# A change to a kernel

A Trainium2 kernel in raw Bass. Each change is traced through the code before it is run; then its result is given, and at the end why.

## The inputs

From the reference program:

~~~python
D_MODEL = 1024
BATCH = 1
SEQ = 512
DEPTH = 1
SSM_HEADS = 16
SSM_HEAD_DIM = 64
SSM_WIDTH = SSM_HEADS * SSM_HEAD_DIM
SSM_GROUPS = 2
SSM_STATE = 128
CONV_WIDTH = 4
CHUNK = 128
CONV_DIM = SSM_WIDTH + 2 * SSM_GROUPS * SSM_STATE
ATT_HEADS = 16
ATT_HEAD_DIM = 64
ATT_WIDTH = ATT_HEADS * ATT_HEAD_DIM
Q_BLOCK = 128
MIX_WIDTH = SSM_WIDTH + ATT_WIDTH
D_FF = 4 * D_MODEL
SPLITS = [SSM_WIDTH,
          SSM_WIDTH + CONV_DIM,
          SSM_WIDTH + CONV_DIM + SSM_HEADS,
          SSM_WIDTH + CONV_DIM + SSM_HEADS + ATT_WIDTH,
          SSM_WIDTH + CONV_DIM + SSM_HEADS + 2 * ATT_WIDTH,
          SSM_WIDTH + CONV_DIM + SSM_HEADS + 3 * ATT_WIDTH]
IN_COLS = SPLITS[-1] + ATT_HEADS
DEEPNORM_ALPHA = (2.0 * DEPTH) ** 0.25
DEEPNORM_BETA = (8.0 * DEPTH) ** -0.25
LN_EPS = 1e-5
RMS_EPS = 1e-5
HEAD_DIM = 64
N_Q_HEADS = 8
N_KV_HEADS = 2
Q_REP = N_Q_HEADS // N_KV_HEADS
ATTN_WIDTH = N_Q_HEADS * HEAD_DIM
KV_WIDTH = N_KV_HEADS * HEAD_DIM
WINDOW = 128
def setup_inputs(seed=0):
    out = dict(first_inputs(seed))
    for name, value in second_inputs(seed + 1).items():
        if name != "x":
            out[name + "_2"] = value
    return out
def setup_inputs(seed=0):
    import zlib
    import numpy as np
    out = dict(_drawn_inputs(seed))
    spreads = {}
    factors = {'conv_b': 6.241,
     'ln1_b': 2.981,
     'ln2_b': 3.117,
     'b_in_2': 3.012,
     'sinks_2': 50.595,
     'ln_v_g_2': 5.92,
     'ln_v_b_2': 25.869,
     'b_spatial_2': 4.199,
     'b_router_2': 3.664,
     'b_gate_2': 8.0,
     'b_up_2': 8.0,
     'b_down_2': 6.376,
     'ln2_b_2': 2.851,
     'b_out_2': 2.905}
    for name, (base, spread) in spreads.items():
        noise = np.random.default_rng([zlib.crc32(name.encode()), seed]).standard_normal(out[name].shape)
        drawn = base * np.exp(spread * noise) if base else spread * noise
        out[name] = __import__('jax').numpy.asarray(drawn.astype(out[name].dtype))
    for name, factor in factors.items():
        out[name] = (out[name] * factor).astype(out[name].dtype)
    return out
~~~

## The kernel

This version passes the check below. Parts that the changes do not touch are left out, as marked.

~~~python
from contextlib import ExitStack
import concourse.bass as bass
from concourse import mybir
F32 = mybir.dt.float32
BF16 = mybir.dt.bfloat16
I32 = mybir.dt.int32
U32 = mybir.dt.uint32
ALU = mybir.AluOpType
ACT = mybir.ActivationFunctionType
AX_X = mybir.AxisListType.X
P = 128
D = 1024
S = 512
T = S // P
KB = D // P
HALF = 512
SSM_HEADS = 16
HEAD = 64
CONV_DIM = 1536
CONV_W = 4
XB = CONV_DIM // P
ATT_HEADS = 16
D_FF = 4096
FG = D_FF // D
Q_HEADS = 8
WIN_COLS = 5664
C_Z, C_XBC, C_DT, C_Q, C_F = 0, 1024, 2560, 2576, 5648
ALPHA = 2.0 ** 0.25
EPS = 1e-5
NEG = -1e30
EXPERTS = 32
FIXED = 2
PERIOD = 5
LONG_FIRST = (0, 2, 1, 3, 4)
GATE_TURN = (0, 1, 2, 0, 2)
TOP_K = 4
CAP = 64
# ... lines 38 to 43 stand in the diff
    pass
def rows_of(w, r0, nb, c0, nc_):
    return w[r0:r0 + nb * P, c0:c0 + nc_].rearrange("(k p) n -> p k n", p=P)
def plan_weights(A):
    w_ada, w_in, w_out = A["w_ada"][0], A["w_in"][0], A["w_out"][0]
    plan = []
    for q in range(4):
        plan.append((("ada1", q), 2048, [(0, 2 * 2048, rows_of(w_ada, 2 * q * P, 2, 0, 2048))]))
    cols = [("xbc", 0), ("xbc", 1), ("xbc", 2), ("z", 0), ("z", 1)]
    gates = 0
    for kind, n in cols:
        c0 = (C_XBC if kind == "xbc" else C_Z) + HALF * n
        plan.append(((kind, n), HALF, [(0, KB * HALF, rows_of(w_in, 0, KB, c0, HALF))]))
        for _ in range(2 if gates < KB else 0):
            plan.append((("ada2", gates), 4096, [(0, 4096, rows_of(w_ada, gates * P, 1, 2048, 4096))]))
            gates += 1
    for j in range(ATT_HEADS // 2):
        plan.append((("qkv", j), P, [(m * KB * P, KB * P, rows_of(w_in, 0, KB, C_Q + m * D + j * P, P))
                                     for m in range(3)]))
    for q in range(4):
        plan.append((("out", q), D, [(0, SLOT, rows_of(w_out, q * HALF, 4, 0, D))]))
    for g, kind in ((g, kind) for g in range(FG) for kind in range(2)):
        for h in range(2 if kind == 0 else 0):
            plan.append((("up", g, h), HALF, [(0, SLOT, rows_of(A["w_ff_in"][0], 0, KB, g * D + h * HALF, HALF))]))
        for h in range(2 if kind == 1 else 0):
            plan.append((("down", g, h), D, [(0, SLOT, rows_of(A["w_ff_out"][0], g * D + h * HALF, 4, 0, D))]))
    w2 = A["w_in_2"][0]
    plan.append((("q2",), HALF, [(0, SLOT, rows_of(w2, 0, KB, 0, HALF))]))
    plan.append((("kv2",), 2 * P, [(0, KB * 2 * P, rows_of(w2, 0, KB, HALF, 2 * P))]))
    plan.append((("g2",), HALF, [(0, SLOT, rows_of(w2, 0, KB, 1280, HALF))]))
    plan.append((("u2",), HALF, [(0, SLOT, rows_of(w2, 0, KB, 768, HALF))]))
    for q in range(2):
        plan.append((("out2", q), D, [(0, SLOT, rows_of(A["w_out_2"][0], q * HALF, 4, 0, D))]))
    return plan
class Weights:
    def __init__(self, nc, ctx, A):
        self.plan = plan_weights(A)
        self.index = {c[0]: n for n, c in enumerate(self.plan)}
        self.ring = ctx.enter_context(nc.sbuf_tensor("weight_ring", [P, RING * SLOT], F32))
        self.landed = [ctx.enter_context(nc.semaphore(f"weights_landed{i}")) for i in range(RING)]
        self.used = ctx.enter_context(nc.semaphore("weights_used"))
        self.weighed = ctx.enter_context(nc.semaphore("gate_rows_weighed"))
        self.weighed2 = ctx.enter_context(nc.semaphore("gate_rows_weighed_pool"))
        self.value, count = [], [0] * RING
        for n, (_, _, parts) in enumerate(self.plan):
            count[n % RING] += 16 * len(parts)
            self.value.append(count[n % RING])
# ... lines 91 to 123 left out
    def step(ins):
        count[0] += 1
        ins.then_inc(sem, 1)
        eng.wait_ge(sem, count[0])
# ... lines 128 to 135 left out
def stage_prepare(nc, A, G):
    with ExitStack() as ctx:
        def sb(name, shape, dt=F32):
            return ctx.enter_context(nc.sbuf_tensor(name, shape, dt))
# ... lines 140 to 152 left out
        ps = G.ps
# ... lines 154 to 263 left out
        def _(dve):
# ... lines 265 to 272 left out
            for m in range(2):
                nc.vector.scalar_tensor_tensor(out=mod_col[:, KB * m:KB * m + KB].rearrange("p (j s) -> p j s", s=4),
                                               in0=turned[:, 2 * m:2 * m + 2, :], scalar=float(m),
# ... lines 276 to 283 left out
def stage_streams(nc, A, G):
    with ExitStack() as ctx:
        def sb(name, shape, dt=F32):
            return ctx.enter_context(nc.sbuf_tensor(name, shape, dt))
        sem = G.sem
        ps = G.ps
        PAD = CONV_W - 1
        raw = sb("conv_in", [P, 3, PAD + S])
        acc = sb("conv_acc", [P, 2, S])
# ... lines 293 to 300 left out
        rows = sb("sum_rows", [48, S])
# ... lines 302 to 304 left out
        part = sb("dtf_parts", [P, S])
# ... lines 306 to 317 left out
        G.stream_read, G.silu_done, G.gates_read, G.mod2_ok = f_read, acc_free, g_all, gstep
# ... lines 319 to 449 left out
        def _(dve):
# ... lines 451 to 489 left out
            for n in range(XB):
# ... lines 491 to 495 left out
                cstep(nc.vector.tensor_scalar(a, raw[:, n % 3, 0:S], w[:, 0, n:n + 1], None, ALU.mult))
                for i in range(1, CONV_W):
                    m = nc.vector.scalar_tensor_tensor(out=a, in0=raw[:, n % 3, i:i + S], scalar=w[:, i, n:n + 1],
# ... lines 499 to 518 left out
            for m in range(2):
                j0 = 2 - 2 * m
                nc.vector.scalar_tensor_tensor(out=G.mod2[:, KB * m:KB * m + KB].rearrange("p (j s) -> p j s", s=4),
                                               in0=turned[:, j0:j0 + 2, :], scalar=float(m),
# ... lines 523 to 525 left out
class Norm:
    def __init__(self, nc, ctx, G, name, gain, shift, rows=None):
        def sem(x):
            return G.sem(f"{name}_{x}")
        self.nc, self.G, self.gain, self.shift = nc, G, gain, shift
        self.u_ok, self.var_ok, self.root_ok = sem("u_ok"), sem("var_ok"), sem("root_ok")
        self.normed, self.step, self.gain_in = sem("normed"), sem("step"), sem("gain_in")
        self.gained, self.ready = sem("gained"), sem("ready")
        self.stats = ctx.enter_context(nc.sbuf_tensor(f"{name}_stats", [P, T, 2, 6], F32))
        self.mv = ctx.enter_context(nc.sbuf_tensor(f"{name}_mv", [P, T, 4], F32))
        self.gb = rows
        if rows is None:
            self.gb = ctx.enter_context(nc.sbuf_tensor(f"{name}_gb", [P, 2, D], F32))
# ... lines 539 to 543 left out
        nc, X = self.nc, self.G.X
# ... lines 545 to 555 left out
        nc, X = self.nc, self.G.X
# ... lines 557 to 561 left out
        nc, X = self.nc, self.G.X
# ... lines 563 to 568 left out
class OutProjection:
# ... lines 570 to 573 left out
    def __init__(self, nc, ctx, A, G):
        def sem(x):
            return G.sem(x)
        self.nc, self.A, self.G = nc, A, G
# ... lines 578 to 587 left out
        self.rr = ctx.enter_context(nc.sbuf_tensor("rms", [P, 2, T], F32))
# ... lines 589 to 591 left out
        G = self.G
# ... lines 593 to 599 left out
        G = self.G
# ... lines 601 to 624 left out
        nc, G, ln = self.nc, self.G, self.ln
# ... lines 626 to 640 left out
        G = self.G
# ... lines 642 to 660 left out
        G = self.G
# ... lines 662 to 669 left out
        nc, G = self.nc, self.G
# ... lines 671 to 700 left out
        nc, G, ln = self.nc, self.G, self.ln
# ... lines 702 to 742 left out
def stage_mixer(nc, A, G):
# ... lines 744 to 747 left out
    with ExitStack() as ctx:
        def sb(name, shape, dt=F32):
            return ctx.enter_context(nc.sbuf_tensor(name, shape, dt))
        sem = G.sem
        ps = G.ps
        B_PROJ, B_LOG, B_TR, B_X, B_Y, B_PV = 0, 2, 4, 5, 6, 7
        qT = sb("qT", [P, 2, S])
        kT = sb("kT", [P, 2, S])
        vv = sb("v_tok", [P, 2, T, P])
        nb = sb("key_bias", [P, 2, S])
        lg = sb("probs", [P, 4, S])
# ... lines 759 to 772 left out
        G.out = out
        block = G.block
        @block.sync
        def _(sp):
# ... lines 777 to 779 left out
            for j in range(PAIRS):
# ... lines 781 to 788 left out
                sp.dma_start(nb[:], G.sums_dram[16 + 2 * j:18 + 2 * j, :].unsqueeze(0)
                             .to_broadcast([P, 2, S])).then_inc(nb_in, 16)
# ... lines 791 to 1187 left out
def stage_ffn(nc, A, G):
    with ExitStack() as ctx:
        def sb(name, shape, dt=F32):
            return ctx.enter_context(nc.sbuf_tensor(name, shape, dt))
        sem = G.sem
        ps = G.ps
        aT = sb("hidden_T", [P, KB, S])
        sums = sb("token_half_sums", [P, 2, 3, 4, S // 2])
# ... lines 1196 to 1208 left out
        def x_operand(f, name):
            if name[0] == "S" and name != "S3":
# ... lines 1211 to 1229 left out
        def _(sp):
# ... lines 1231 to 1233 left out
            sp.wait_ge(G.y_zeroed, 16 * (-(-(LIST - EXPERTS) * CAP // P)))
# ... lines 1235 to 1239 left out
        def _(act):
            act.wait_ge(zeros_ok, 1)
            for r in range(EXPERTS * CAP, LIST * CAP, P):
                n = min(P, LIST * CAP - r)
# ... lines 1244 to 1480 left out
def stage_second(nc, A, G):
    NB = 2 * T
    with ExitStack() as ctx:
        def sb(name, shape, dt=F32):
            return ctx.enter_context(nc.sbuf_tensor(name, shape, dt))
        sem = G.sem
        ps = G.ps
        qT = sb("q2T", [P, 4, S])
        kT = sb("k2T", [P, S])
# ... lines 1490 to 1493 left out
        mixT = sb("mix2T", [P, KB, S])
# ... lines 1495 to 1518 left out
        def _(sp):
# ... lines 1520 to 1532 left out
            for t in range(T):
                sp.wait_ge(ln.ready, t + 1)
                for half in range(2):
                    sp.dma_start(G.h_dram[2 * t * P:2 * (t + 1) * P, :].rearrange("(p a) (n j) -> p a n j", a=2, n=2)[:, half],
# ... lines 1537 to 1715 left out
                m.then_inc(q["sgT_done"], 1)
            pe.wait_ge(q["sgT_ok"], 4)
            for h in range(2):
                G.W.wait(pe, ("out2", h))
            def out(t):
                if t >= 2:
                    pe.wait_ge(q["y_read"], t - 1)
                for h in range(2):
                    for k in range(KB):
                        w = G.W.view(("out2", k // 4))
                        m = nc.tensor.matmul(ps[:, 2 * (t % 2) + h, :], mixT[:, k, t * P:(t + 1) * P],
                                             w[:, k % 4, h * HALF:(h + 1) * HALF], start=(k == 0), stop=(k == KB - 1))
                m.then_inc(q["y_done"], 1)
            def turn_x(t):
                pe.wait_ge(ln.ready, t + 1)
                if t:
                    pe.wait_ge(q["h_ok"], 2 * t)
                for k in range(KB):
                    m = nc.tensor.transpose(ps[:, 4 + k // 4, (k % 4) * P:(k % 4 + 1) * P], G.X[:, t, k * P:(k + 1) * P],
                                            G.ident[:])
                m.then_inc(q["turned"], 1)
            def router(t):
                pe.wait_ge(q["h_ok"], 2 * (t + 1))
                if t >= 2:
                    pe.wait_ge(q["rl_read"], t - 1)
                for k in range(KB):
                    m = nc.tensor.matmul(ps[:, 6 + t % 2, 0:EXPERTS], G.hT[:, k, t * P:(t + 1) * P], G.w_router[:, k, :],
                                         start=(k == 0), stop=(k == KB - 1))
                m.then_inc(q["rl_done"], 1)
            out(0)
            out(1)
            turn_x(0)
            out(2)
            pe.wait_ge(G.router_in, 32)
            router(0)
            turn_x(1)
            out(3)
            router(1)
            turn_x(2)
            router(2)
            turn_x(3)
            router(3)
        @block.vector
        def _(dve):
            table = chain(dve, q["table_ok"])
            dve.wait_ge(q["iota_ok"], 3 + PERIOD)
# ... lines 1762 to 1768 stand in the diff
            for j in range(4):
                dve.wait_ge(q["fm_done"], j + 1)
                nc.vector.tensor_scalar(qT[:, j, :], ps[:, j, :], G.pcol[:, R_B2 + j:R_B2 + j + 1], HEAD ** -0.5,
                                        ALU.add, ALU.mult).then_inc(q["q_ok"], 1)
                if j == 1:
                    dve.wait_ge(q["params"], 16 * 7)
                    for t in range(T):
                        nc.vector.scalar_tensor_tensor(out=G.X[:, t, :], in0=G.X[:, t, :], scalar=ALPHA, in1=b_out[:],
                                                       op0=ALU.mult, op1=ALU.add).then_inc(q["pre_ok"], 1)
            dve.wait_ge(q["fm_done"], 5)
            nc.vector.tensor_scalar(kT[:], ps[:, 4, :], G.pcol[:, R_B2 + 4:R_B2 + 5], None, ALU.add).then_inc(q["k_ok"], 1)
            dve.wait_ge(q["fm_done"], 6)
            dve.wait_ge(q["params"], 16 * 7)
            nc.vector.tensor_tensor(vt[:], ps[:, 5, :].rearrange("p (t n) -> p t n", n=P), bc_mid(tb[:, 0:P], T),
                                    ALU.add).then_inc(q["v_ok"], 1)
            def softmax(n):
                blk, kv = n // 2, n % 2
                lo = 0 if blk else P
                sink = sinks[:, 4 * kv:4 * kv + 4]
                step = lambda ins: sm(ins)
                dve.wait_ge(q["lg_done"], n + 1)
                if n == 0:
                    dve.wait_ge(window_ok, 2)
                if n >= 2:
                    dve.wait_ge(q["pt_done"], n - 1)
                for h in range(4):
                    x = nc.vector.tensor_tensor_reduce(
                        out=pr[:, n % 2, h, lo:], in0=ps[:, 2 + h // 2, (h % 2) * 256 + lo:(h % 2) * 256 + 256],
                        in1=window[:, lo:], scale=1.0, scalar=-3.0e38, op0=ALU.add, op1=ALU.max,
                        accum_out=st[:, 0, h:h + 1])
                x.then_inc(lg_read, 1)
                dve.wait_ge(lg_read, n + 1)
                step(nc.vector.tensor_tensor(st[:, 0, :], st[:, 0, :], sink, ALU.max))
                step(nc.vector.tensor_tensor(st[:, 3, :], sink, st[:, 0, :], ALU.subtract))
                nc.vector.tensor_scalar(st[:, 1, :], st[:, 0, :], -1.0, None, ALU.mult).then_inc(q["neg_ok"], 1)
            def inverse(n):
                dve.wait_ge(q["esink_ok"], n + 1)
                dve.wait_ge(q["exp_ok"], n + 1)
                sm(nc.vector.tensor_tensor(st[:, 4, :], st[:, 2, :], st[:, 3, :], ALU.add))
                nc.vector.reciprocal(st[:, 5, :], st[:, 4, :]).then_inc(q["rinv_ok"], 1)
            g3 = g[:].rearrange("p t (a n) -> p (t a) n", n=HEAD)
            gx3 = gx[:].rearrange("p t (a n) -> p (t a) n", n=HEAD)
            step = chain(dve, q["gstep"])
            def spatial_weights():
                dve.wait_ge(q["wt_done"], 1)
                for h in range(2):
# ... lines 1815 to 1910 left out
def stage_route(nc, A, G):
    TK = T * TOP_K
    E = EXPERTS
    ctx = G.stage
    def sb(name, shape, dt=F32):
        return ctx.enter_context(nc.sbuf_tensor(name, shape, dt))
    sem = G.sem
    ps = G.ps
    X = G.experts
    top, idx, neg = G.top, G.top_at, G.neg_top
    iota, rank, steps, tok, tok2, place = G.iota, G.rank, G.steps, G.tok, G.tok2, G.place
    idxf = sb("choice_expert", [P, T, TOP_K])
    ex = sb("gate_exp", [P, T, TOP_K])
    gsum = sb("gate_sum", [P, 2, T])
    oh = sb("choice_onehot", [P, TK, E])
    pick = sb("picked", [P, TK, E])
    mem = sb("members", [P, T, E])
    cmpn = sb("count_steps", [P, E, MOST - 1])
    sel = sb("choice_position", [P, TK])
    cmpp = sb("position_steps", [P, TK, MOST - 1])
    over = sb("over", [P, TK])
    sl = sb("choice_slot", [P, TK])
    col = sb("choice_col", [P, TK])
    rowf = sb("choice_rowf", [P, TK])
    kept, final = sb("choice_kept_back", [P, TK]), sb("final_slot", [P, 1])
    colhot = sb("col_onehot", [P, TK, P])
    slothot = sb("slot_token_gate", [P, TK, 2, LIST])
    G.late_tiles = [colhot[:, 4 * n:4 * n + 4, :].rearrange("p a s -> p (a s)") for n in range(4)]
    G.late_tiles += [slothot[:, 4 * n:4 * n + 4].rearrange("p a b s -> p (a b s)") for n in range(4)]
    nrow = sb("slots_row", [P, E])
    key = sb("order_key", [E, E])
    sq = sb("order_square", [E, E])
    n_col, k_col, r_col, p_col, u_col = (sb(x, [E, 1]) for x in (
        "slots_col", "key_col", "rank_col", "place_col", "upto_col"))
    M = X.place_onehot
    diag = sb("place_diag", [E, E])
    tab = sb("upto_and_order", [E, 2, E])
    before = sb("slots_before", [E, E])
    Z = sb("slot_places", [E, LIST])
    upto = sb("upto_row", [P, 2, E])
    sef = sb("slot_expertf", [P, LIST])
    new = sb("slot_new", [P, LIST])
    names = "step exp_ok mem_ok cnt_done hot_ok hot_used list_done".split()
    q = {x: sem("rt_" + x) for x in names}
    share = sb("gate_matrix", [P, T, E])
    place_list_ok = G.place_list_ok = sem("rt_token_place_ok")
    place_ok, tab_ok, before_ok, Z_ok, hop, list_ok, ids_ok = (sem("rt_" + x) for x in (
        "place_ok", "tab_ok", "before_ok", "slot_places_ok", "hop", "list_ok", "ids_ok"))
    G.list_ok = list_ok
    share_ok, share_turned, tables_ok = (sem("rt_" + x) for x in ("share_ok", "share_turned", "gate_matrix_T_ok"))
    G.share_T_ok = tables_ok
    G.bias_sum = sem("rt_bias_sum")
    block = G.block
    @block.sync
    def _(sp):
        sp.dma_start(X.b_down[:], A["b_down_2"][0]).then_inc(X.down_rows_in, 16)
        X.prefetch(sp)
    @block.gpsimd
    def _(pool):
        pool.wait_ge(G.h_out, 32 * T)
# ... lines 1971 to 1977 stand in the diff
        for m, name in enumerate(("b_gate_2", "b_up_2")):
            act.dma_start(X.b_rows[:, m, :], A[name][0]).then_inc(X.rows_in[m], 16)
        for t in range(T):
            nc.scalar.activation(ex[:, t, :], top[:, t, 0:TOP_K], ACT.Exp, bias=neg[:, t:t + 1],
                                 accum_out=gsum[:, 0, t:t + 1]).then_inc(q["exp_ok"], 1)
        act.wait_ge(share_turned, 1)
        nc.scalar.copy(X.share_T[:], ps[0:E, 5, :]).then_inc(tables_ok, 1)
        act.wait_ge(tables_ok, 1)
    @block.tensor
    def _(pe):
        pe.wait_ge(q["mem_ok"], 1)
        for t in range(T):
            m = nc.tensor.matmul(ps[:, 2, 0:E], G.ones[:], mem[:, t, :], start=(t == 0), stop=(t == T - 1))
        m.then_inc(q["cnt_done"], 1)
        for t in range(T):
            for b in range(t):
                nc.tensor.matmul(ps[:, 1, t * E:(t + 1) * E], G.ones[:], mem[:, b, :], start=(b == 0), stop=False)
            m = nc.tensor.matmul(ps[:, 1, t * E:(t + 1) * E], G.strict[:], mem[:, t, :], start=(t == 0), stop=True)
        m.then_inc(q["cnt_done"], 1)
        pe.wait_ge(share_ok, 1)
        for t in range(T):
            x = nc.tensor.transpose(ps[0:E, 5, t * P:(t + 1) * P], share[:, t, :], G.ident[:])
        x.then_inc(share_turned, 1)
        one = G.ones[0:E, :]
        pe.wait_ge(place_ok, 1)
        nc.tensor.matmul(ps[:, 6, 0:E], one, diag[:], start=True, stop=True).then_inc(hop, 1)
        pe.wait_ge(tab_ok, 1)
        nc.tensor.matmul(ps[:, 7, 0:2 * E], one, tab[:].rearrange("p a e -> p (a e)"), start=True, stop=True)
        nc.tensor.matmul(ps[0:E, 7, 2 * E:2 * E + 1], tab[:, 0, :], G.ones[0:E, 0:1], start=True, stop=True)\
            .then_inc(hop, 1)
        pe.wait_ge(before_ok, 1)
        nc.tensor.matmul(ps[:, 6, 2 * E:3 * E], one, before[:], start=True, stop=True).then_inc(hop, 1)
        pe.wait_ge(Z_ok, 1)
        nc.tensor.matmul(ps[:, 7, 4 * E:4 * E + LIST], one, Z[:], start=True, stop=True).then_inc(hop, 1)
        pe.wait_ge(tables_ok, 1)
        pe.wait_ge(X.down_rows_in, 16)
        X.bias_product(ps, 0, 4).then_inc(G.bias_sum, 1)
        X.bias_product(ps, 1, 0).then_inc(G.bias_sum, 1)
        for c in range(TK):
            pe.wait_ge(q["hot_ok"], c // 8 + 1)
            x = nc.tensor.matmul(ps[:, 3, 0:2 * LIST], colhot[:, c, :],
                                 slothot[:, c].rearrange("p a s -> p (a s)"), start=(c == 0), stop=(c == TK - 1))
        x.then_inc(q["list_done"], 1)
        X.turn_bias(pe, ps, 0)
# ... lines 2022 to 2028 stand in the diff
        nc.vector.tensor_reduce(mem[:], oh[:].rearrange("p (t k) e -> p t e k", k=TOP_K), AX_X, ALU.add)\
            .then_inc(q["mem_ok"], 1)
        dve.wait_ge(q["exp_ok"], T)
        step(nc.vector.reciprocal(gsum[:, 1, :], gsum[:, 0, :]))
        step(nc.vector.tensor_tensor(G.gates[:], ex[:], bc_last(gsum[:, 1, :], TOP_K), ALU.mult))
        step(nc.vector.tensor_tensor(pick[:], oh[:], bc_last(G.gates[:].rearrange("p t k -> p (t k)"), E), ALU.mult))
        nc.vector.tensor_reduce(share[:], pick[:].rearrange("p (t k) e -> p t e k", k=TOP_K), AX_X, ALU.add)\
            .then_inc(share_ok, 1)
        dve.wait_ge(q["cnt_done"], 1)
        step(nc.vector.tensor_tensor(cmpn[:], bc_last(ps[:, 2, 0:E], MOST - 1), bc_mid(steps[:], E), ALU.is_gt))
        step(nc.vector.tensor_reduce(nrow[:], cmpn[:], AX_X, ALU.add))
        step(nc.vector.tensor_scalar(nrow[:], nrow[:], 1.0, None, ALU.add))
        eye, numbers, own = G.ident[0:E, 0:E], iota[0:E, 0:E], tok[0:E, 0:1]
        nc.vector.scalar_tensor_tensor(out=key[:], in0=nrow[0:E, :], scalar=float(E), in1=numbers, op0=ALU.mult,
                                       op1=ALU.subtract)
        step(nc.vector.tensor_tensor(sq[:], nrow[0:E, :], eye, ALU.mult))
        nc.vector.tensor_scalar(key[:, 0:FIXED], numbers[:, 0:FIXED], -1.0, None, ALU.mult)
        step(nc.vector.tensor_reduce(n_col[:], sq[:], AX_X, ALU.add))
        step(nc.vector.tensor_tensor(sq[:], key[:], eye, ALU.mult))
        step(nc.vector.tensor_reduce(k_col[:], sq[:], AX_X, ALU.add))
        step(nc.vector.tensor_scalar(sq[:], key[:], k_col[:, 0:1], None, ALU.is_gt))
        step(nc.vector.tensor_reduce(r_col[:], sq[:], AX_X, ALU.add))
        step(nc.vector.tensor_scalar(M[:], place[:], r_col[:, 0:1], None, ALU.is_equal))
        step(nc.vector.tensor_tensor(sq[:], M[:], numbers, ALU.mult))
        step(nc.vector.tensor_reduce(p_col[:], sq[:], AX_X, ALU.add))
        nc.vector.tensor_scalar(diag[:], eye, p_col[:, 0:1], None, ALU.mult).then_inc(place_ok, 1)
        nc.vector.tensor_scalar(tab[:, 0, :], numbers, p_col[:, 0:1], n_col[:, 0:1], ALU.is_ge, ALU.mult)
        nc.vector.tensor_scalar(tab[:, 1, :], M[:], own, None, ALU.mult).then_inc(tab_ok, 1)
        dve.wait_ge(q["cnt_done"], 2)
        oh4 = oh[:].rearrange("p (t k) e -> p t k e", k=TOP_K)
        pick4 = pick[:].rearrange("p (t k) e -> p t k e", k=TOP_K)
        for t in range(T):
            x = nc.vector.tensor_tensor(pick4[:, t], oh4[:, t], bc_mid(ps[:, 1, t * E:(t + 1) * E], TOP_K), ALU.mult)
        dve.wait_ge(hop, 1)
        nc.vector.tensor_scalar(before[:], ps[0:E, 6, 0:E], p_col[:, 0:1], n_col[:, 0:1], ALU.is_gt, ALU.mult)\
            .then_inc(before_ok, 1)
        step(x)
        step(nc.vector.tensor_reduce(sel[:], pick[:], AX_X, ALU.add))
        dve.wait_ge(hop, 2)
        nc.vector.tensor_copy(upto[:], ps[:, 7, 0:2 * E].rearrange("p (a e) -> p a e", e=E))
        step(nc.vector.tensor_copy(u_col[:], ps[0:E, 7, 2 * E:2 * E + 1]))
        nc.vector.tensor_scalar(Z[:], iota[0:E, 0:LIST], u_col[:, 0:1], None, ALU.is_ge).then_inc(Z_ok, 1)
        step(nc.vector.tensor_tensor(cmpp[:], bc_last(sel[:], MOST - 1), bc_mid(steps[:], TK), ALU.is_ge))
        step(nc.vector.tensor_reduce(over[:], cmpp[:], AX_X, ALU.add))
        nc.vector.scalar_tensor_tensor(out=col[:], in0=over[:], scalar=-float(CAP), in1=sel[:], op0=ALU.mult, op1=ALU.add)
        dve.wait_ge(hop, 3)
        step(nc.vector.tensor_tensor(pick[:], oh[:], bc_mid(ps[:, 6, 2 * E:3 * E], TK), ALU.mult))
        step(nc.vector.tensor_reduce(sl[:], pick[:], AX_X, ALU.add))
        step(nc.vector.tensor_tensor(sl[:], sl[:], over[:], ALU.add))
        choice_gates = G.gates[:].rearrange("p t k -> p (t k)")
        for h in range(2):
            at = slice(8 * h, 8 * h + 8)
            nc.vector.tensor_tensor(colhot[:, at, :], bc_mid(rank[:], 8), bc_last(col[:, at], P), ALU.is_equal)
            step(nc.vector.tensor_tensor(slothot[:, at, 0, :], bc_mid(iota[:, 0:LIST], 8), bc_last(sl[:, at], LIST),
                                         ALU.is_equal))
            step(nc.vector.tensor_tensor(slothot[:, at, 1, :], slothot[:, at, 0, :], bc_last(choice_gates[:, at], LIST),
                                         ALU.mult))
            x = slothot[:, at, 0, :].rearrange("p (t k) s -> p t k s", k=TOP_K)
            for t in range(2):
                y = nc.vector.tensor_scalar(x[:, t], x[:, t], tok2[:, 2 * h + t:2 * h + t + 1], None, ALU.mult)
            y.then_inc(q["hot_ok"], 1)
        nc.vector.scalar_tensor_tensor(out=rowf[:], in0=sl[:], scalar=float(CAP), in1=col[:], op0=ALU.mult, op1=ALU.add)
        step(nc.vector.tensor_scalar(final[:], upto[:, 0, E - 1:E], -2.0, None, ALU.add))
        step(nc.vector.tensor_scalar(kept[:], sl[:], final[:, 0:1], float(2 * LIST * CAP), ALU.is_ge, ALU.mult))
        step(nc.vector.tensor_tensor(rowf[:], rowf[:], kept[:], ALU.add))
        nc.vector.tensor_scalar(G.choice_row[:], rowf[:], float(MAX_SLOTS * CAP), None, ALU.min)
        for m in range(2):
            nc.vector.tensor_scalar(G.last_slot[:, m:m + 1], upto[:, 0, E - 1:E], -1.0 - m, None, ALU.add)
        nc.vector.tensor_copy(G.end_slot[:], upto[:, 0, :])
        nc.vector.tensor_copy(G.order[:], upto[:, 1, :])
        dve.wait_ge(hop, 4)
        step(nc.vector.tensor_scalar(sef[:], ps[:, 7, 4 * E:4 * E + LIST], float(E - 1), None, ALU.min))
        nc.vector.tensor_scalar(G.slot_bias[:], sef[:], 2.0 * KB, None, ALU.mult)
        nc.vector.tensor_scalar(G.slot_need[:], sef[:], 16.0, 16.0, ALU.mult, ALU.add)
        step(nc.vector.tensor_tensor(new[:, 1:], sef[:, 1:], sef[:, 0:LIST - 1], ALU.subtract))
# ... lines 2104 to 2114 stand in the diff
    return half.rearrange("p (n k) -> p k n", k=2)[:, j % 2, :]
class Experts:
    MATS = 3
    PARTS = 4
    B_BIAS = 2
    def __init__(self, nc, ctx, A, G):
        self.nc, self.A = nc, A
        self.ring = ctx.enter_context(nc.sbuf_tensor("expert_ring", [P, self.MATS + 1, KB, D], F32))
        self.bias_T = ctx.enter_context(nc.sbuf_tensor("expert_bias_T", [P, EXPERTS * 2 * KB], F32))
        self.b_down = ctx.enter_context(nc.sbuf_tensor("b_down_rows", [EXPERTS, D], F32))
        self.place_onehot = ctx.enter_context(nc.sbuf_tensor("place_onehot", [EXPERTS, EXPERTS], F32))
# ... lines 2126 to 2131 stand in the diff
        self.landed = [[ctx.enter_context(nc.semaphore(f"expert_landed{m}_{c}")) for c in range(self.PARTS)]
                       for m in range(self.MATS)]
    def load(self, sp, m, c, e, place=None):
        w = self.A[("w_gate_2", "w_up_2", "w_down_2")[m]][0]
        k0, nk = c * KB // self.PARTS, KB // self.PARTS
        if m < 2:
            src = w[bass.ds(e, 1), :, :].rearrange("a (p k) n -> p (a k) n", k=KB)[:, k0:k0 + nk, :]
        else:
            src = w[bass.ds(e, 1), k0 * P:(k0 + nk) * P, :].rearrange("a (p k) n -> p (a k) n", p=P)
        sp.dma_start(self.ring[:, m if place is None else place, k0:k0 + nk, :], src).then_inc(self.landed[m][c], 16)
    def bias_product(self, ps, t, b):
        for h in range(2):
            x = self.nc.tensor.matmul(ps[:, b + h, :], self.share_T[:, t * P:(t + 1) * P],
                                      self.b_down[:, h * HALF:(h + 1) * HALF], start=True, stop=True)
        return x
    def turn_bias(self, pe, ps, m):
        pe.wait_ge(self.rows_in[m], 16)
        for k in range(KB):
            rows = paired_rows(self.b_rows[:, m, (k % 2) * HALF:(k % 2 + 1) * HALF], k // 2)
            x = self.nc.tensor.matmul(ps[:, self.B_BIAS, (m * KB + k) * EXPERTS:(m * KB + k + 1) * EXPERTS],
                                      rows, self.place_onehot[:], start=True, stop=True)
        return x
    def prefetch(self, sp):
        for m in range(self.MATS):
            for c in range(self.PARTS):
                self.load(sp, m, c, 0)
def stage_experts(nc, A, G):
    X = G.experts
    PARTS = X.PARTS
    ctx = G.stage
    def sb(name, shape, dt=F32):
        return ctx.enter_context(nc.sbuf_tensor(name, shape, dt))
    sem = G.sem
    ps = G.ps
    xg, ids = X.xg, X.ids
    xTg = sb("slot_xT_gate", [P, KB, CAP])
    x_now = G.hT[:, 2, :].rearrange("p (k c) -> p k c", c=CAP)
    gate_tok, up_tok, y = G.late_tiles[0:3]
    gt, up, sg = (x.rearrange("p (k c) -> p k c", c=CAP) for x in G.late_tiles[3:6])
    hT = G.late_tiles[6].rearrange("p (j n) -> p j n", n=P)
    xTu = G.late_tiles[7].rearrange("p (k c) -> p k c", c=CAP)
    tick = sb("tick", [1, 4])
    names = ("tick_ok ids_ok x_turned xg_ok xu_ok g_copied u_copied g_turned u_turned g_biased g_clamped sg_ok gated "
             "u_biased u_clamped hT_ok bias_added "
             "y_ok stored bias_turned bias_ok gain_in var_ok root_ok centred scaled step out_done").split()
    q = {x: sem("ex_" + x) for x in names}
    held = sem("ex_held")
# ... lines 2179 to 2197 left out
    block = G.block
    def loop(eng, body, ending=None):
        last = eng.value_load(G.last_slot[0:1, 0:1], min_val=EXPERTS - 1, max_val=MAX_SLOTS - 1)
        body(1, True)
        with eng.Fori(2, last + 1 if ending is None else last) as i:
            body(i, False)
        if ending:
            ending(last)
        return last
    def need(eng, i):
        src = G.slot_need[0:1, i:i + 1] if isinstance(i, int) else G.slot_need[0:1, bass.ds(i, 1)]
        return eng.value_load(src, min_val=16, max_val=16 * EXPERTS)
    @block.sync
    def _(sp):
        for c in range(PARTS):
            sp.wait_ge(X.landed[0][c], 16)
            X.load(sp, 0, c, 1, X.MATS)
        sp.wait_ge(G.list_ok, 1)
        for p in range(1, EXPERTS):
            end = sp.value_load(G.end_slot[0:1, p - 1:p], min_val=p, max_val=MAX_SLOTS)
            e = sp.value_load(G.order[0:1, p:p + 1], min_val=0, max_val=EXPERTS - 1)
            turns = [1, 2]
            if p + 1 < EXPERTS:
                following = sp.value_load(G.order[0:1, p + 1:p + 2], min_val=0, max_val=EXPERTS - 1)
                turns.insert(GATE_TURN[p % PERIOD], 0)
            for m in turns:
                for c in range(PARTS):
                    if m == 0:
                        sp.wait_ge(moved[c], end)
                        X.load(sp, 0, c, following, X.MATS)
                    else:
                        sp.wait_ge(used[m][c], end)
                        X.load(sp, m, c, e)
        for a, name in enumerate(("ln2_g_2", "ln2_b_2")):
            sp.dma_start(gain_shift[:, a, :], A[name][0:1, :].to_broadcast([P, D])).then_inc(q["gain_in"], 16)
        for t in range(T):
            sp.wait_ge(q["scaled"], t + 1)
            sp.dma_start(A["out"][0, t * P:(t + 1) * P, :], G.X[:, t, :]).then_inc(q["out_done"], 16)
        sp.wait_ge(q["out_done"], 16 * T)
    @block.gpsimd
    def _(pool):
        def hold(i):
            if not (isinstance(i, int) and i == 0):
                pool.wait_ge(held, i)
            nc.gpsimd.tensor_tensor(tick[:, 1:2], tick[:, 0:1], tick[:, 0:1], ALU.add).then_inc(held, 1)
        def gather(i):
            at = slice(i, i + 1) if isinstance(i, int) else bass.ds(i, 1)
# ... lines 2245 to 2251 stand in the diff
            gather(i + 1)
        nc.gpsimd.memset(tick[:, 0:2], 0.0).then_inc(q["tick_ok"], 1)
        pool.wait_ge(q["tick_ok"], 1)
        nc.gpsimd.memset(tick[:, 2:3], 0.0).then_inc(held, 1)
        nc.gpsimd.memset(tick[:, 3:4], 0.0).then_inc(q["ids_ok"], 1)
        pool.wait_ge(q["x_turned"], 1)
        gather(1)
        last = loop(pool, body)
        before = pool.value_load(G.last_slot[0:1, 1:2], min_val=EXPERTS - 2, max_val=MAX_SLOTS - 2)
        pool.wait_ge(G.xg_in, last * 16 + 32)
        for c in range(PARTS):
            pool.wait_ge(moved[c], last)
        pool.wait_ge(G.y_out, before * 32)
        nc.gpsimd.tensor_tensor(tick[:, 2:3], tick[:, 0:1], tick[:, 0:1], ALU.add).then_inc(q["stored"], 1)
        pool.wait_ge(q["stored"], 1)
        for n in range(T * TOP_K):
            if n == KB:
                pool.wait_ge(q["g_done"], last + 1)
                nc.gpsimd.tensor_tensor(tick[:, 2:3], tick[:, 0:1], tick[:, 0:1], ALU.add).then_inc(q["stored"], 1)
                pool.wait_ge(q["stored"], 2)
            nc.gpsimd.indirect_dma_start(plain(n), None, G.y_dram[:, :],
                                         bass.IndirectOffsetOnAxis(G.choice_row[:, n:n + 1], 0)).then_inc(row_in[n], 16)
    @block.scalar
    def _(act):
        def side_by_side(tile):
            return tile.rearrange("q (a k p) -> q a k p", a=2, k=2)
        def paired(bank):
            return bank.rearrange("q (a p k) -> q a k p", a=2, k=2)
        def x_for_gate(i):
            act.wait_ge(q["x_turned"], i + 1)
            nc.scalar.copy(xTg[:], x_now).then_inc(q["xg_ok"], 1)
        def x_for_up(i):
            nc.scalar.copy(xTu, x_now).then_inc(q["xu_ok"], 1)
        def gate_copy(i):
            act.wait_ge(q["g_done"], i + 1)
            if not (isinstance(i, int) and i == 0):
                act.wait_ge(q["g_turned"], i)
            nc.scalar.copy(side_by_side(gate_tok), paired(ps[:, B_G, :])).then_inc(q["g_copied"], 1)
        def up_copy(i):
            act.wait_ge(q["u_done"], i + 1)
            if not (isinstance(i, int) and i == 0):
                act.wait_ge(q["u_turned"], i)
            nc.scalar.copy(side_by_side(up_tok), paired(ps[:, B_U, :])).then_inc(q["u_copied"], 1)
        def sigmoid(i):
            act.wait_ge(q["g_clamped"], i + 1)
            nc.scalar.activation(sg, gt, ACT.Sigmoid, scale=1.702).then_inc(q["sg_ok"], 1)
        def store(i):
            act.wait_ge(q["y_ok"], i + 1)
            for h in range(2):
                act.dma_start(G.y_dram[bass.ds(i * CAP, CAP), h * HALF:(h + 1) * HALF],
                              y[h * CAP:(h + 1) * CAP, :]).then_inc(G.y_out, 16)
        def move_gate(i):
            at = G.slot_source[0:1, i:i + 1] if isinstance(i, int) else G.slot_source[0:1, bass.ds(i, 1)]
# ... lines 2305 to 2308 left out
            for c in range(PARTS):
                act.wait_ge(X.landed[0][c], landed)
                nc.scalar.copy(flat_ring[:, c * size:(c + 1) * size], flat_ring[:, bass.ds(source + c * size, size)])\
# ... lines 2312 to 2337 left out
    def _(pe):
# ... lines 2339 to 2389 left out
        pe.wait_ge(G.place_list_ok, 1)
# ... lines 2391 to 2426 left out
    def _(dve):
        def columns(i, which):
            src = G.slot_bias[0:1, i:i + 1] if isinstance(i, int) else G.slot_bias[0:1, bass.ds(i, 1)]
            at = dve.value_load(src, min_val=0, max_val=(EXPERTS - 1) * 2 * KB)
            return X.bias_T[:, bass.ds(at + which * KB, KB)].unsqueeze(2).to_broadcast([P, KB, CAP])
        def turn_x(i):
# ... lines 2433 to 2435 left out
            for token_half in range(2):
                rows = slice(CAP * token_half, CAP * token_half + CAP)
                cols = slice(CAP // 2 * token_half, CAP // 2 * token_half + CAP // 2)
                for n in range(2):
                    x = nc.vector.transpose(x_now[CAP * n:CAP * n + CAP, :, cols],
                                            xg[rows, 256 * n:256 * n + 256].rearrange("p (c k) -> p k c", k=KB))
# ... lines 2442 to 2464 left out
        def result(i, first, to=y):
# ... lines 2466 to 2468 left out
            at = slice(i, i + 1) if isinstance(i, int) else bass.ds(i, 1)
# ... lines 2470 to 2488 left out
        nc.vector.tensor_scalar(away[:], G.iota[:, 0:T], -float(P), None, ALU.mult).then_inc(away_ok, 1)
# ... lines 2490 to 2494 left out
        dve.wait_ge(G.place_list_ok, 1)
        for m in range(2):
            nc.vector.tensor_scalar(final_at[:, m, :], away[:], G.slot_place[:, bass.ds(last - m, 1)], None, ALU.add)\
# ... lines 2498 to 2502 left out
        step = chain(dve, q["step"])
# ... lines 2504 to 2531 left out
def make_shared(nc, ctx, A):
    def sb(name, shape, dt=F32):
        return ctx.enter_context(nc.sbuf_tensor(name, shape, dt))
    def sem(name):
        return ctx.enter_context(nc.semaphore(name))
    G = Shared()
    G.ps = ctx.enter_context(nc.psum_tensor("banks", [P, 8, HALF], F32))
    G.ident, G.tri, G.strict, G.ones, G.late = (sb(x, [P, P]) for x in ("ident", "tri", "strict", "ones", "late"))
    G.ident_bf, G.causal_bf, G.before_bf = (sb(x, [P, P], BF16) for x in ("ident_bf", "causal_bf", "before_bf"))
    G.pcol = sb("param_cols", [P, P])
    G.mod2 = sb("mod2_cols", [P, 2 * KB])
    G.c_act = sb("c_act", [P, KB])
    G.hT = sb("hT", [P, KB, S])
    G.sums_dram = nc.dram_tensor("running_sums", [32, S], F32)
    G.h_dram = nc.dram_tensor("h_halves", [2 * S, HALF], F32)
    G.y_dram = nc.dram_tensor("expert_rows", [LIST * CAP, D], F32)
    G.h_out, G.y_out, G.y_zeroed = sem("h_out"), sem("y_out"), sem("y_zeroed")
    G.sums_out, G.decays_ok, G.dtf_in = sem("sums_out"), sem("decays_ok"), sem("dtf_in")
    G.gate_bias_in, G.xg_in = sem("gate_bias_in"), sem("xg_in")
    G.router_in = sem("router_in")
# ... lines 2552 to 2554 left out
        G.stage = ctx
        G.block = ctx.enter_context(nc.Block())
# ... lines 2557 to 2560 left out
        G.block = ctx.enter_context(nc.Block())
# ... lines 2562 to 2565 left out
def run_stage(nc, A, G, stage, last=False):
    with ExitStack() as ctx:
        made = []
        def sem(name):
            made.append(ctx.enter_context(nc.semaphore(name)))
            return made[-1]
        G.sem = sem
# ... lines 2573 to 2579 left out
def build(nc, A):
    with ExitStack() as ctx:
        G = make_shared(nc, ctx, A)
        def sbc(c, name, shape, dt=F32):
            return c.enter_context(nc.sbuf_tensor(name, shape, dt))
        with ExitStack() as first:
            G.W = Weights(nc, first, A)
            with ExitStack() as gates:
                G.gate = sbc(gates, "gates", [P, 2, D])
                G.mixer_tiles = m = ExitStack()
                G.mixT = sbc(m, "mixT", [P, 2 * KB, S])
                G.xbcT = sbc(m, "xbcT", [P, XB, S])
# ... lines 2592 to 2599 left out
                G.X = ctx.enter_context(nc.sbuf_tensor("X", [P, T, D], F32, side="right"))
                run_stage(nc, A, G, stage_streams_to_ffn)
            G.w_router = ctx.enter_context(nc.sbuf_tensor("w_router", [P, KB, EXPERTS], F32, side="right"))
            G.b_router = ctx.enter_context(nc.sbuf_tensor("b_router", [P, EXPERTS], F32, side="right"))
            G.logits = ctx.enter_context(nc.sbuf_tensor("router_logits", [P, T, EXPERTS], F32, side="right"))
            G.top = ctx.enter_context(nc.sbuf_tensor("top8", [P, T, 8], F32, side="right"))
            G.top_at = ctx.enter_context(nc.sbuf_tensor("top8_index", [P, T, 8], U32, side="right"))
            G.iota, G.rank, G.steps, G.tok, G.tok2, G.place = (
                ctx.enter_context(nc.sbuf_tensor("route_" + name, shape, F32, side="right"))
                for name, shape in (("iota", [P, P]), ("rank", [P, P]), ("steps", [P, MOST - 1]), ("tok", [P, T]),
                                    ("tok2", [P, T]), ("place", [EXPERTS, EXPERTS])))
            G.neg_top = ctx.enter_context(nc.sbuf_tensor("neg_top", [P, T], F32, side="right"))
            run_stage(nc, A, G, stage_second)
        G.gates = sbc(ctx, "choice_gates", [P, T, TOP_K])
        G.choice_row = sbc(ctx, "choice_row", [P, T * TOP_K], I32)
        G.slot_tokens = sbc(ctx, "slot_tokens", [P, LIST], I32)
        G.slot_bias = sbc(ctx, "slot_bias_at", [P, LIST], I32)
        G.slot_need = sbc(ctx, "slot_need", [P, LIST], I32)
        G.end_slot = sbc(ctx, "end_slot", [P, EXPERTS], I32)
        G.slot_gates = sbc(ctx, "slot_gates", [P, LIST])
        G.slot_place = sbc(ctx, "slot_token_place", [P, LIST])
        G.order = sbc(ctx, "expert_order", [P, EXPERTS], I32)
        G.slot_source = sbc(ctx, "slot_source", [P, LIST], I32)
        G.last_slot = sbc(ctx, "last_slot", [P, 2], I32)
# ... lines 2624 to 2631 left out
_OUTS = [((1, S, D), 'float32')]
# ... lines 2633 to 2650 left out
~~~

## The check

Each version is built for the chip and then run in the instruction-level simulator with its race detector on. The run must end, and the outputs must be finite and agree with the reference within bounds. A version can fail by a data race, a semaphore race, a deadlock, NaN or inf, wrong values, a read of memory that it has not written, or a refusal by the build. The simulator fills memory that was never written with NaN and refuses most reads of bytes that still belong to an earlier tile.

## Change 1, to the kernel above

~~~diff
--- before.py
+++ after.py
@@ -38,6 +38,7 @@
 MAX_SLOTS = S * TOP_K // CAP + EXPERTS - 1
 LIST = MAX_SLOTS + 1
 MOST = S // CAP
+NO_ROW = 4096.0
 SLOT = 4096
 RING = 4
 class Shared:
@@ -1762,7 +1763,7 @@
             nc.vector.tensor_copy(G.place[:], place_i[0:EXPERTS, :])
             table(nc.vector.tensor_copy(G.iota[:], iota_i[:]))
             table(nc.vector.tensor_copy(G.tok[:], tok_i[:]))
-            nc.vector.tensor_scalar(G.tok2[:], G.tok[:], 2.0, None, ALU.mult)
+            nc.vector.tensor_scalar(G.tok2[:], G.tok[:], 2.0, -NO_ROW, ALU.mult, ALU.add)
             nc.vector.tensor_copy(G.rank[:, 0:CAP], G.iota[:, 0:CAP])
             nc.vector.tensor_copy(G.rank[:, CAP:], G.iota[:, 0:CAP])
             nc.vector.tensor_scalar(G.steps[:], G.iota[:, 1:MOST], float(CAP), None, ALU.mult)
@@ -1971,7 +1972,9 @@
         pool.wait_ge(list_ok, 1)
         nc.gpsimd.tensor_copy(X.ids[:], G.slot_tokens[:, 0:1]).then_inc(ids_ok, 1)
         pool.wait_ge(ids_ok, 1)
-        nc.gpsimd.indirect_dma_start(X.xg[:], None, G.h_dram[:, :], bass.IndirectOffsetOnAxis(X.ids[:, 0:1], 0))\
+        pool.wait_ge(X.xg_clear, 1)
+        nc.gpsimd.indirect_dma_start(X.xg[:], None, G.h_dram[:, :], bass.IndirectOffsetOnAxis(X.ids[:, 0:1], 0),
+                                     bounds_check=2 * S - 1, oob_is_err=False)\
             .then_inc(G.xg_in, 16)
     @block.scalar
     def _(act):
@@ -2022,7 +2025,13 @@
     @block.vector
     def _(dve):
         step = chain(dve, q["step"])
+        nc.vector.memset(X.xg[:], 0.0).then_inc(X.xg_clear, 1)
         nc.vector.memset(new[:, 0:1], 0.0)
+        step(nc.vector.memset(X.limit[:], 2.0 * NO_ROW))
+        for quarter in range(4):
+            x = nc.vector.memset(X.limit[32 * quarter:32 * quarter + 1, :], 2.0 * S - 1.0)
+        x.then_inc(X.limit_ok, 1)
+        dve.wait_ge(X.limit_ok, 1)
         step(nc.vector.tensor_copy(idxf[:], idx[:, :, 0:TOP_K]))
         step(nc.vector.tensor_tensor(oh[:], bc_mid(iota[:, 0:E], TK), bc_last(idxf[:].rearrange("p t k -> p (t k)"), E),
                                      ALU.is_equal))
@@ -2104,11 +2113,13 @@
         nc.vector.tensor_scalar(G.slot_source[:], new[:], float(3 * KB * D), None, ALU.mult)
         dve.wait_ge(q["list_done"], 1)
         nc.vector.tensor_copy(G.slot_gates[:], ps[:, 3, LIST:2 * LIST])
-        nc.vector.tensor_scalar(G.slot_place[:], ps[:, 3, 0:LIST], 0.5, None, ALU.mult).then_inc(place_list_ok, 1)
+        nc.vector.tensor_scalar(G.slot_place[:], ps[:, 3, 0:LIST], NO_ROW, 0.5, ALU.add, ALU.mult)\
+            .then_inc(place_list_ok, 1)
         for quarter in range(4):
             token_half, row_half = quarter // 2, quarter % 2
             x = nc.vector.tensor_scalar(G.slot_tokens[32 * quarter:32 * quarter + 32, :],
-                                        ps[32 * token_half:32 * token_half + 32, 3, 0:LIST], float(row_half), None, ALU.add)
+                                        ps[32 * token_half:32 * token_half + 32, 3, 0:LIST], NO_ROW + row_half,
+                                        X.limit[32 * token_half:32 * token_half + 32, 0:1], ALU.add, ALU.min)
         x.then_inc(list_ok, 1)
 def paired_rows(src, j):
     half = src[:, (j // 2) * 2 * P:(j // 2 + 1) * 2 * P]
@@ -2126,6 +2137,9 @@
         self.b_rows = G.hT[0:EXPERTS, 0:4, :].rearrange("p (m k) s -> p m (k s)", m=2)
         self.rows_in = [ctx.enter_context(nc.semaphore(f"{x}_bias_rows_in")) for x in ("gate", "up")]
         self.xg = ctx.enter_context(nc.sbuf_tensor("slot_x", [P, HALF], F32))
+        self.limit = ctx.enter_context(nc.sbuf_tensor("row_limit", [P, 1], F32))
+        self.limit_ok = ctx.enter_context(nc.semaphore("row_limit_ok"))
+        self.xg_clear = ctx.enter_context(nc.semaphore("slot_x_clear"))
         self.ids = ctx.enter_context(nc.sbuf_tensor("slot_ids", [P, 1], I32))
         self.down_rows_in = ctx.enter_context(nc.semaphore("down_bias_rows_in"))
         self.share_T = ctx.enter_context(nc.sbuf_tensor("gate_matrix_T", [EXPERTS, S], F32))
@@ -2245,7 +2259,8 @@
             nc.gpsimd.tensor_copy(ids[:], G.slot_tokens[:, at]).then_inc(q["ids_ok"], 1)
             pool.wait_ge(q["ids_ok"], i + 1)
             hold(i)
-            nc.gpsimd.indirect_dma_start(xg[:], None, G.h_dram[:, :], bass.IndirectOffsetOnAxis(ids[:, 0:1], 0))\
+            nc.gpsimd.indirect_dma_start(xg[:], None, G.h_dram[:, :], bass.IndirectOffsetOnAxis(ids[:, 0:1], 0),
+                                         bounds_check=2 * S - 1, oob_is_err=False)\
                 .then_inc(G.xg_in, 16)
         def body(i, first):
             pool.wait_ge(q["x_turned"], i + 1)
~~~

### Trace

1. Hunks in order.
 - `NO_ROW = 4096.0` is a new constant.
 - `G.tok2` becomes `2*tok - 4096`, with ops mult then add.
 - The route-stage gather into `X.xg` gains `wait_ge(X.xg_clear, 1)`, `bounds_check=2 * S - 1` and `oob_is_err=False`.
 - The DVE stream of `stage_route` gains a memset of `X.xg`, a full memset of `X.limit` to 8192, four one-partition memsets to 1023, and a wait on `X.limit_ok`.
 - `G.slot_place` becomes `(ps + 4096) * 0.5`. `G.slot_tokens` becomes `min(ps + 4096 + row_half, limit)`. Both read bank 3.
 - `Experts` gains one [P, 1] tile and two semaphores.
 - The loop gather gains the same bounds arguments.

2. Encoding. `tok2[:, t]` was 0, 2, ..., 1022 and is now -4096, -4094, ..., -3074. It multiplies `slothot[:, at, 0, :]`. Does that spoil the gate half? `slothot[:, at, 1, :]` is computed under `step` from the plain one-hot before the `tok2` multiply, so the gates are untouched.
 With h=0, t=0 and 1 use columns 0 and 1; with h=1 they use columns 2 and 3. This is token block `2*h+t`, matching choices 4t to 4t+3.
 PE accumulates c=0..15 into `ps[:, 3, 0:2*LIST]` (128 columns). An occupied (col, slot) cell receives exactly one nonzero product, `2*tok-4096`; an empty cell receives 0. These integers need at most 13 bits and are exact in fp32.

3. Decoding of tokens.
 - Token 0, row_half 0: -4096 + 4096 = 0.
 - Token 257, row_half 1: -3582 + 4097 = 515.
 - Token 511, row_half 1: -3074 + 4097 = 1023.
 - Empty cell: 4096 or 4097, then the minimum with the limit.
 Does the limit damage a real row? Its smallest value is 1023, equal to the largest real row, so no real index changes. The int32 output holds all of these exactly.

4. Limit layout. The full memset writes 8192, and `step` waits for it. The loop then writes partitions 0, 32, 64 and 96 with 1023. The reads take `X.limit[0:32]` or `X.limit[32:64]`, whose first partitions hold 1023. Row 0 of each quarter is therefore always in bounds: an empty one gathers row 1023, and the other empty rows keep 4096 or 4097. The full write and the single writes overlap, but `step` stands between them. The four single writes are disjoint. `x.then_inc(X.limit_ok, 1)` sits on the last; the Trainium skill's PSUM page states that the VectorE queue is strict FIFO, and the wait follows before any use. All 128 bytes-wide rows of the column are written before the read.

5. Operand legality. The `slot_tokens` instruction has one PSUM tensor input, one immediate and one SBUF pointer scalar of 32 partitions. Input and scalar start together at partition 0 or 32; output starts are 0, 32, 64 and 96. The Trainium skill's VectorE page allows a scalar to be an fp32 immediate or a [P, 1] operand; only two pointers must share a dtype. There are not two SBUF tensor inputs, so its quadrant hang cannot arise. Single-partition memsets start at quadrant boundaries. An immediate first with a pointer second is a new order of kinds in the printed code; the rule for scalar operands names no restriction on position.

6. `slot_place`. Occupied: `(2*tok - 4096 + 4096) * 0.5 = tok`, as before. Empty: 2048 instead of 0. Who reads it? `final_at` adds `away = -128*t`, giving 2048, 1920, 1792, 1664. The comparison that consumes `final_at` is in lines left out. If it is against `iota` 0..127, no empty row matches, where earlier an empty row matched token 0 with a gate of 0. Either way the cell's gate in `ps[:, 3, LIST:]` is 0, so its contribution vanishes while y is finite.

7. Can y be non-finite for skipped rows? The first gather follows `memset(X.xg[:], 0.0)` over [P, 512], so skipped rows read 0. Gather 1 and later leave earlier slots' rows, which are finite activations. The result differs from the old token-0 filler only in rows with no choice. `choice_row` is `sl*CAP + col` for choices before the last two slots, so those y rows are never fetched for a token; the choices in the last two slots are sent to `MAX_SLOTS*CAP`. A slot past the last one gathers only four rows of index 1023, which is inside the 1024 rows of `h_dram`.

8. Bounds. `h_dram` has `2*S = 1024` rows and the check value is 1023. If the limit were exclusive, row 1023 would be dropped and token 511 would be wrong. The name and the value `2 * S - 1` fit an inclusive largest index; the Trainium skill does not say. Indices 4096 and 4097 lie beyond in either reading.
 Does a partly skipped gather still raise `G.xg_in` by 16? The wait `last * 16 + 32` counts `last + 2` gathers (0 to last+1). The Trainium skill's DMA page says all 16 engines post the increment on SWDGE whatever the transfer shape. It does not treat skipped rows specifically.

9. Ordering on `xg`. In the route stage the memset increments `X.xg_clear`. Pool waits for it before the DMA. The wait lines of `turn_x` are left out, but it was already a reader of a gathered tile. Its reads of unwritten rows see the memset, ordered through `xg_clear` and the DMA. Later gathers write only after `pool.wait_ge(q["x_turned"], i + 1)`, and `gather(1)` comes after `x_turned >= 1`. A partial write touches a subset of the bytes previously written, so no new conflicting pair appears.

10. Could the early DVE memset strike another tile's bytes? `X.xg` is its own `Experts` tensor, and the printed route code names no other writer before the gather. The h_dram stores may still be in flight at stage entry, since Pool waits for `G.h_out >= 32 * T`. Their source expression is left out; `G.X`, the normed tile, is allocated on the outer context and lives on, so it cannot share the bytes of `xg`.

11. Deadlock. Pool's new wait is met by DVE's first instruction. `limit_ok` is raised and waited for on DVE in order. Neither forms a cycle. Each new semaphore has one increment and one threshold, so no mixed meeting is possible. The new tile adds 4 bytes per partition before padding; two semaphores are added.

12. Weighing. The encoding, clamp, initialisation and stale rows all close. The riskiest new access is the bounded gather that leaves rows of `xg` unwritten; `nc.vector.memset(X.xg[:], 0.0).then_inc(X.xg_clear, 1)` with Pool's wait closes it. Residual doubt rests on the bound being inclusive and on the hidden `final_at` comparison. The forecast is a pass.

Verdict before the run: it passes the check (chance of passing: 86 in 100).

### Result

The version passed the check. It also gave the right result on a Trainium2 chip.

## Why change 1 passed

A near version failed with a data race:

~~~text
RaceCondition: Single-core race (core 0)
WRITE(row_limit) without proper synchronization with prior op WRITE(row_limit) which is DVE instruction #1148, but this WRITE is only synchronized with DVE instructions through #1145.
Prior Instruction I-6888 : DVE Memset out=[dt.float32@row_limit_set:[[1, 128], [1, 1]]] mode=Const constant=1174405120 
Current Instruction I-6889 : DVE Memset out=[dt.float32@row_limit_set:[[1, 1], [1, 1]]] mode=Const constant=1149222912 
~~~

From that version to this one:

~~~diff
--- before.py
+++ after.py
@@ -2028,5 +2028,5 @@
         nc.vector.memset(X.xg[:], 0.0).then_inc(X.xg_clear, 1)
         nc.vector.memset(new[:, 0:1], 0.0)
-        nc.vector.memset(X.limit[:], 2.0 * NO_ROW)
+        step(nc.vector.memset(X.limit[:], 2.0 * NO_ROW))
         for quarter in range(4):
             x = nc.vector.memset(X.limit[32 * quarter:32 * quarter + 1, :], 2.0 * S - 1.0)
~~~

The riskiest spot is the double write of `X.limit`. `nc.vector.memset(X.limit[:], 2.0 * NO_ROW)` covers partitions 0 to 127 with 8192. The loop then rewrites partitions 0, 32, 64 and 96 with 1023. The second value must survive, or the first row of an empty quarter would not be clamped to 1023.

Both writes are on the Vector engine. The near version left the first one without a semaphore. The message names the pair: I-6888 writes `row_limit` over 128 partitions with constant 1174405120, which is 8192.0. I-6889 writes one partition with constant 1149222912, which is 1023.0. It says the second is synchronised only through #1145, while the first is #1148. The rule comes from the message: queue order alone does not order two overlapping writes of the Vector engine for the checker. In this version `step(...)` adds an increment and a wait before the loop. The four short writes are disjoint, and `limit_ok` guards the later readers.

The rest holds too. Tokens decode as `2*tok - 4096 + 4096 + row_half`, at most 1023. The `xg_clear` wait puts zeros under rows that the first bounded gather skips.

The trace in hindsight. The forecast was right. Step 4 decided it: it saw that the full and single-partition writes overlap and named `step` as what stands between them. 

Step 4 leans on strict FIFO for the increment on the last short memset, which is thinner than a completion order.

Step 6 rested on the left-out comparison using `final_at`, and step 9 on the left-out waits of `turn_x`. Step 10 leaned on a left-out source of the `h_dram` stores. Step 8 guessed that the bound is inclusive and that a partly skipped gather still raises `G.xg_in` by 16. The passing check and the correct chip result settle these doubts for this input.

To carry over. When a sentinel tile is filled whole and then partly overwritten on the same Vector queue, check for a semaphore wait between the two overlapping writes, as well as one before the first reader.
